# A change to a kernel

A Trainium2 kernel in raw Bass. Each change is traced through the code before it is run; then its result is given, and at the end why.

## The inputs

From the reference program:

~~~python
D_MODEL = 1024
BATCH = 1
SEQ = 256
DEPTH = 2
HY_WIDTH = 768
HY_EMB = 33
HY_FFN = 64
HY_FAST_DECAY_PCT = 0.3
HY_SLOW_DECAY_PCT = 1.5
HY_TARGET = 1e-2
HEAD_DIM = 64
ATT_GROUPS = ((128, 1), (512, 4), (2048, 16))
HEADS_PER_GROUP = 4
N_HEADS = HEADS_PER_GROUP * len(ATT_GROUPS)
ATT_WIDTH = N_HEADS * HEAD_DIM
ATT_OUT = HEADS_PER_GROUP * HEAD_DIM
ROPE_THETA = 10000.0
N_BRANCHES = 2
IN_SPLITS = (3 * HY_WIDTH, ATT_WIDTH, ATT_WIDTH, ATT_WIDTH, D_MODEL, D_MODEL)
IN_COLS = sum(IN_SPLITS)
N_EXPERTS = 16
N_GROUPS = 4
EXPERTS_PER_GROUP = N_EXPERTS // N_GROUPS
TOP_K = 2
D_EXPERT = 512
NORM_EPS = 1e-6
MASK_VALUE = -1e30
kernel_name = "hybrid_hyena_dilated_attn_grouped_moe_encoder"
_drawn_inputs = setup_inputs
def setup_inputs(seed: int = 0) -> dict:
    key = jax.random.key(seed)
    ks = iter(jax.random.split(key, 32))
    def nrm(shape, scale):
        return jax.random.normal(next(ks), shape, jnp.float32) * scale
    D, E, F = D_MODEL, N_EXPERTS, D_EXPERT
    C3 = 3 * HY_WIDTH
    return {
        "x": nrm((BATCH, SEQ, D), 1.0),
        "c": nrm((BATCH, D), 1.0),
        "norm1_g": 1.0 + nrm((DEPTH, D), 0.02),
        "norm2_g": 1.0 + nrm((DEPTH, D), 0.02),
        "w_ada": nrm((DEPTH, D, 6 * D), D ** -0.5),
        "b_ada": nrm((DEPTH, 6 * D), 0.02),
        "w_in": nrm((DEPTH, D, IN_COLS), D ** -0.5),
        "w_sc": nrm((DEPTH, 3, C3), 3 ** -0.5),
        "b_sc": nrm((DEPTH, C3), 0.02),
        "hf_w1": nrm((DEPTH, HY_EMB, HY_FFN), HY_EMB ** -0.5),
        "hf_b1": nrm((DEPTH, HY_FFN), 0.1),
        "hf_w2": nrm((DEPTH, HY_FFN, HY_FFN), HY_FFN ** -0.5),
        "hf_b2": nrm((DEPTH, HY_FFN), 0.1),
        "hf_w3": nrm((DEPTH, HY_FFN, HY_FFN), HY_FFN ** -0.5),
        "hf_b3": nrm((DEPTH, HY_FFN), 0.1),
        "hf_w4": nrm((DEPTH, HY_FFN, 2 * HY_WIDTH), 0.01),
        "hf_freq": 1.0 + nrm((DEPTH, HY_FFN), 0.01),
        "hy_bias": nrm((DEPTH, HY_WIDTH), 0.5),
        "w_br_h": nrm((DEPTH, HY_WIDTH, D), HY_WIDTH ** -0.5),
        "w_br_a": nrm((DEPTH, ATT_OUT, D), ATT_OUT ** -0.5),
        "w_out": nrm((DEPTH, D, D), D ** -0.5),
        "router_w": nrm((D, E), D ** -0.5),
        "router_bias": nrm((E,), 0.01),
        "moe_w1": nrm((DEPTH, E, D, F), D ** -0.5),
        "moe_w3": nrm((DEPTH, E, D, F), D ** -0.5),
        "moe_w2": nrm((DEPTH, E, F, D), F ** -0.5),
        "final_g": 1.0 + nrm((D,), 0.02),
    }
def setup_inputs(seed=0):
    import zlib
    import numpy as np
    out = dict(_drawn_inputs(seed))
    spreads = {}
    factors = {'hf_freq': 8.0, 'final_g': 2.796}
    for name, (base, spread) in spreads.items():
        noise = np.random.default_rng([zlib.crc32(name.encode()), seed]).standard_normal(out[name].shape)
        drawn = base * np.exp(spread * noise) if base else spread * noise
        out[name] = __import__('jax').numpy.asarray(drawn.astype(out[name].dtype))
    for name, factor in factors.items():
        out[name] = (out[name] * factor).astype(out[name].dtype)
    return out
~~~

## The kernel

This version passes the check below. Parts that the changes do not touch are left out, as marked.

~~~python
from collections import deque
from contextlib import ExitStack
import numpy as np
import concourse.bass as bass
from concourse import mybir
F32 = mybir.dt.float32
I32 = mybir.dt.int32
ALU = mybir.AluOpType
ACT = mybir.ActivationFunctionType
AX = mybir.AxisListType
P = 128
D = 1024
# ... lines 13 to 15 left out
ND = D // P
# ... lines 17 to 21 left out
HD = 64
# ... lines 23 to 51 left out
W = 512
# ... lines 53 to 167 left out
def trunk_kernel(nc, t, out):
    with ExitStack() as ctx:
# ... lines 170 to 188 left out
        g1b = wide[:, 2 * 8 * W - D:2 * 8 * W]
# ... lines 190 to 268 left out
        mT = xn[:, :, :].rearrange("p t d -> p (t d)").rearrange("p (k n) -> p k n", k=ND)
        mtmp = region(W)
# ... lines 271 to 309 left out
        fing = g1b
        def hw4(l, b, n):
            rows = slice(l * FFN, (l + 1) * FFN)
# ... lines 313 to 317 left out
        bank = [ctx.enter_context(nc.psum_tensor(f"bank{i}", [P, 512], F32)) for i in range(8)]
# ... lines 319 to 356 left out
        v_chain = sem("v_chain")
# ... lines 358 to 409 left out
        p_wo = sem("p_wo")
        v_wo = sem("v_wo")
# ... lines 412 to 437 left out
        a_actT = sem("a_actT")
        p_selT = sem("p_selT")
        a_selT = sem("a_selT")
        p_down = sem("p_down")
        p_half = sem("p_half")
        v_yS = sem("v_yS")
        p_sc = sem("p_sc")
        v_acc = sem("v_acc")
        def spill_sems(tag):
            return {n: sem(f"{n}_{tag}") for n in (
                "x_in", "x_sel", "x_hg", "x_ahg", "x_vhg", "x_up", "x_sil", "x_act", "x_turn", "x_aturn",
                "x_down", "x_yS", "x_sc", "x_acc")}
        spill = [spill_sems(L) for L in range(DEPTH)]
        def head(L):
            yield from (("ada", b) for b in range(N_EARLY) if L == 0)
            for b in range(8):
                yield "in", b
                if N_EARLY + b < N_LATE:
                    yield "ada", N_EARLY + b
            yield from (("in", 8), ("in", IN_A), ("ada", N_LATE), ("ada", N_LATE + 1), ("in", IN_A + 1))
            for b in range(2):
                if L + 1 < DEPTH:
                    yield "next", b
                yield "brh", b
            for b in range(2):
                if L + 1 < DEPTH:
                    yield "next", 2 + b
                yield "in", IN_A + 2 + b
            yield from (("bra", 0), ("out", 0), ("out", 1))
        loads = []
        for L in range(DEPTH):
            loads += [(L,) + key + (None,) for key in head(L)]
            loads += [(L, "moe", (s, m, e), h) for s in range(STEPS) for m in range(3) for h in range(2)
                      for e in range(max(TILES[s]) + 1)]
        plan = {}
        def place_blocks():
            landings = [0] * len(halves)
            free = [(u, None) for u in range(EXTRA)]
            for key in loads:
                L, kind, b, half = key
                if kind == "moe":
                    if (b, half) == ((0, 0, 0), 0):
                        free = [(u, None) for u in (TABLE, EXTRA, EXTRA + 1, EXTRA + 2)]\
                            + [f for f in free if f[0] < EXTRA] + [(EXTRA + 3, None)]
                        if L + 1 == DEPTH:
                            free.insert(12, (ROWS, None))
                    if (b, half) == ((0, 1, 0), 0):
                        free.append((TAIL, None))
                    u, old = free.pop(0)
                    while (L, u) in LAST and b[0] > LAST[L, u]:
                        u, old = free.pop(0)
                    plan[key] = halves[u], u, landings[u] + 16, [old]
                    free.append((u, key))
                else:
                    at = {u: i for i, (u, _) in enumerate(free)}
                    r = min((r for r in range(RING) if 2 * r in at and 2 * r + 1 in at),
                            key=lambda r: max(at[2 * r], at[2 * r + 1]))
                    olds = [free[at[2 * r + h]][1] for h in range(2)]
                    free = [f for f in free if f[0] // 2 != r]
                    u = 2 * r
                    plan[key] = ring[r], u, landings[u] + 16, olds[:1] if olds[0] == olds[1] else olds
                    free += [(u, key), (u + 1, key)]
                landings[u] += 16
        place_blocks()
        def slot(L, kind, b, half=None):
            space, u, value, _ = plan[L, kind, b, half]
            return space, slot_in[u], value
        def released(L, kind, b, half):
            if kind == "ada":
                return (p_ada, b + 1) if L == 0 and b < N_EARLY else (v_ada, L * N_ADA + b + 1)
            if kind == "next":
                return v_ada, (L + 1) * N_ADA + b + 1
            if kind == "in":
                if b < 4:
                    return p_u, L * NSC + 4 * b + 4
                if b < 7:
                    return p_qk, L * 6 + 2 * b - 7
                return (p_v, L * 3 + (1, 3)[b - 7]) if b < IN_A else (p_gate, L * 8 + 2 * (b - IN_A) + 2)
            if kind == "brh":
                return p_br, L * 8 + 2 * b + 2
# ... lines 518 to 524 stand in the diff
            return (p_up, (L * STEPS + s) * 2 + 1 + m) if m < 2 else (p_down, (L * STEPS + s + 1) * 2)
        def acc(L, n):
            if N_EARLY <= n < N_LATE:
                return acc_main[n % 2]
            return (acc_next if L or n >= N_LATE else acc_start)[n % 2]
        def rate_bank(l, n):
            return filter_bank(l, n) if l else bank[1 + n]
        def spectra_after(L, c):
            u = 2 * (c - FILTER_C)
            return range(u, u + 2) if L == 0 and c >= FILTER_C and u < 8 else ()
        def taps_after(L, c):
            return range(4 + 2 * c, 6 + 2 * c) if L == 0 and c < 2 else ()
        def nyquist_after(L, c):
            return L == 0 and c == FILTER_C + 4
        def taps_in(L, s, spot):
            return range(4 * spot, 4 * spot + 4) if L + 1 < DEPTH and s == TAPS_STEP else ()
        def spectra_in(L, s, spot):
            return range(4 * spot, 4 * spot + 4) if L + 1 < DEPTH and s == SPECTRA_STEP else ()
        def nyquist_in(L, s):
            return L + 1 < DEPTH and s == SPECTRA_STEP + 1
        def filter_bank(L, n):
            return bank[(5, 4 if L else 7)[n]]
        s_settled = sem("s_settled")
        v_ss = sem("v_ss")
        v_rs = sem("v_rs")
        a_xn1 = sem("a_xn1")
        def settle(eng):
            eng.sem_inc(s_settled, 1)
        block = ctx.enter_context(nc.Block())
        @block.sync
        def _(sp):
            sp.dma_start(zpos[0:EMB, :], t["zpos"]).then_inc(s_mlp, 16)
            sp.dma_start(hw1[:, :, :], t["hf_w1"].rearrange("l k n -> k l n")).then_inc(s_mlp, 16)
            for n, name in ((0, "hf_b1"), (3, "hf_freq")):
                sp.dma_start(hrow[n:n + 1, :], t[name].rearrange("(a l) n -> a (l n)", a=1)).then_inc(s_mlp, 16)
            for n in range(2):
                sp.dma_start(rates[32 * n:32 * n + 1, :], t["decay"][n:n + 1, :]).then_inc(s_rates, 16)
            for L, kind, b, half in loads:
                _, u, _, olds = plan[L, kind, b, half]
                dst, landing, _ = slot(L, kind, b, half)
                for old in olds:
                    if old:
                        done, value = released(*old)
                        sp.wait_ge(done, value)
                    elif u == TABLE:
                        sp.wait_ge(p_br, L * 8 + 1)
                    elif u == ROWS:
                        sp.wait_ge(p_br, L * 8 + 8)
                    elif u == TAIL:
                        sp.wait_ge(v_sel, L * STEPS + 2)
                    elif u == EXTRA + 3:
                        sp.wait_ge(v_wo, (L + 1) * 4)
                    elif u >= EXTRA:
                        sp.wait_ge(p_br, L * 8 + 4)
                if kind == "bra":
                    sp.dma_start(dst[:, 0:2 * D].rearrange("p (k f) -> p k f", f=D),
                                 t["w_br_a"][L, :, :].rearrange("(k p) f -> p k f", p=P)).then_inc(landing, 16)
                elif kind == "brh":
                    sp.dma_start(dst[:, 0:NH_CH * W].rearrange("p (k f) -> p k f", f=W),
                                 t["w_br_h"][L, :, b * W:(b + 1) * W].rearrange("(k p) f -> p k f", p=P))\
                      .then_inc(landing, 16)
                elif kind == "moe":
                    s, m, e = b
                    if (m, e, half) == (0, 0, 0) and s >= len(FIXED):
                        if s == len(FIXED):
                            sp.wait_ge(v_order, L + 1)
                            sp.sem_inc(s_settled, 1)
                        experts = [sp.value_load(order_i[0:1, r:r + 1], min_val=0, max_val=NE - 1)
                                   for r in RANKS[s]]
                    elif s < len(FIXED):
                        experts = FIXED[s]
                    name, order = ("moe_w1", "moe_w3", "moe_w2")[m], "(p k) f -> p k f"
                    part = slice(half * (NF if m == 2 else ND) // 2, (half + 1) * (NF if m == 2 else ND) // 2)
                    sp.dma_start(dst.rearrange("p (k f) -> p k f", f=D if m == 2 else FE),
                                 t[name][L, experts[e], :, :].rearrange(order, p=P)[:, part, :]).then_inc(landing, 16)
                else:
                    l = L + (kind == "next")
                    src = {"ada": t["w_ada"], "next": t["w_ada"], "in": t["w_in"], "out": t["w_out"]}[kind]
                    sp.dma_start(dst[:, :].rearrange("p (k f) -> p k f", f=W),
                                 src[l, :, b * W:(b + 1) * W].rearrange("(k p) f -> p k f", p=P)).then_inc(landing, 16)
# ... lines 605 to 610 left out
        def _(pool):
# ... lines 612 to 625 left out
            for L in range(DEPTH):
# ... lines 627 to 637 left out
                for n, g in ((2, g1b), (5, g2b)):
# ... lines 639 to 642 left out
                for j in range(4):
                    half = slice(64 * (j % 2), 64 * (j % 2) + 64)
# ... lines 645 to 660 left out
        def _(pe):
            def mm(dst, lhsT, rhs, start, stop):
                return pe.matmul(dst, lhsT, rhs, start=start, stop=stop, skip_group_check=True)
# ... lines 664 to 666 left out
            def keep_clock_short(b, n):
                for _ in range(n):
                    mm(bank[b][:, 0:P], ident, ident, True, True)
            for L in range(DEPTH):
# ... lines 671 to 741 left out
                if L == 0:
# ... lines 743 to 751 left out
                    for s, w in ((1, hw2), (2, hw3)):
                        pe.wait_ge(a_fh, s)
                        settle(pe)
                        for l in range(DEPTH):
                            rows = slice(l * FFN, (l + 1) * FFN)
# ... lines 757 to 765 left out
                    keep_clock_short(3, 7)
# ... lines 767 to 783 left out
                    keep_clock_short(7, 3)
                    ada_post(3)
                    keep_clock(7, 2)
                    keep_clock_short(7, 2)
                else:
                    keep_clock(6, 12)
                    keep_clock_short(6, 2)
# ... lines 791 to 840 left out
                def conv_back(c):
# ... lines 842 to 845 left out
                    part = slice(c * P, (c + 1) * P)
# ... lines 847 to 889 left out
                def scores(tt):
                    if tt:
                        pe.wait_ge(v_s, L * NT + tt)
                    for xx in range(2):
                        for hh in range(HPG):
                            rows = slice(hh * HALF, (hh + 1) * HALF)
                            mm(bank[hh][:, 0:SEQ], qr[rows, 0, xx, tt * P:(tt + 1) * P], kr[rows, 0, xx, :],
                               xx == 0, xx == 1)
                    for c in range(2):
                        part = slice((2 * tt + c) * CLASS, (2 * tt + c + 1) * CLASS)
                        for g in (1, 2):
                            for xx in range(2):
                                for hh in range(HPG):
                                    rows = slice(hh * HALF, (hh + 1) * HALF)
# ... lines 904 to 914 left out
                def values(u):
                    tt, hh = u // HPG, u % HPG
                    pe.wait_ge(a_pt, L * UNITS + u + 1)
                    rows, cols = slice(hh % 2 * HD, hh % 2 * HD + HD), slice(hh * HD, (hh + 1) * HD)
                    o = hh // 2 * SEQ + tt * P
                    for kt in range(NT):
                        mm(bank[6][rows, o:o + P], v0[:, kt, cols], pT[:, kt * P:(kt + 1) * P], kt == 0, False)
                    for c in range(2):
                        last = mm(bank[6][rows, o + c * CLASS:o + (c + 1) * CLASS], v12[:, 2 * tt + c, cols],
# ... lines 924 to 927 left out
                    if q >= 1 and half == 0:
                        pe.wait_ge(a_gate, L * 8 + 2 * q + tt - 1)
                    for k in range(4 * half, 4 * half + 4):
                        last = mm(bank[(7, 4)[tt]][:, :], hT[:, k, tt * P:(tt + 1) * P], w[:, k, :],
                                  k == 0, k == ND - 1)
                    if half:
                        last.then_inc(p_gate, 1)
                pe.wait_ge(v_sh, 2 * L + 1)
                near_values()
                pe.wait_ge(v_qk, (L + 1) * 6)
                scores(0)
                class_values(0)
                scores(1)
                class_values(1)
                pe.wait_ge(a_v, (L + 1) * 3)
                for u in range(UNITS):
                    turn_prob(u)
                    gate(u // 4, u // 2 % 2, u % 2)
                    values(u)
                    if u in (2, 4):
                        ada_post(N_LATE + (u - 2) // 2)
                    if u == 5:
                        pe.wait_ge(v_sh, 2 * L + 2)
                        pe.wait_ge(v_mod, (L + 1) * 4)
                        mm(bank[1][:, 0:NE], ones, shift_sum, True, True).then_inc(p_sh, 1)
                if L + 1 < DEPTH:
                    ada_post(0, L + 1)
                def branch(q, w, src, ks, o):
                    for tt in range(NT):
                        if q >= 1:
                            pe.wait_ge(v_br, L * 8 + 2 * q + tt - 1)
                        for k in range(ks):
                            last = mm(bank[2 + tt][:, :], src[:, k, tt * P:(tt + 1) * P], w[:, k, o:o + W],
                                      k == 0, k == ks - 1)
                        last.then_inc(p_br, 1)
                for q in range(2):
                    wv = landed("brh", q)[:, 0:NH_CH * W].rearrange("p (k f) -> p k f", f=W)
                    branch(q, wv, x0T, NH_CH, 0)
                    if L + 1 < DEPTH:
                        ada_post(1 + q, L + 1)
                for q in (2, 3):
                    for tt in range(NT):
                        gate(q, tt, 0)
                        gate(q, tt, 1)
                        if L + 1 < DEPTH and (q, tt) == (2, 1):
                            ada_post(3, L + 1)
                wv = landed("bra", 0)[:, 0:2 * D].rearrange("p (k f) -> p k f", f=D)
                pe.wait_ge(a_yat, L + 1)
                branch(2, wv, yatT, 2, 0)
                branch(3, wv, yatT, 2, W)
                for k in range(ND):
                    if k % 4 == 0:
                        pe.wait_ge(v_br, L * 8 + 6 + k // 2)
                    for tt in range(NT):
                        last = pe.transpose(bank[(5, 6, 7, 4)[k // 2]][:, (k % 2) * SEQ + tt * P:(k % 2) * SEQ + (tt + 1) * P],
                                            merged[:, tt, k * P:(k + 1) * P], ident)
                    if k % 2:
                        last.then_inc(p_mt, 1)
                if L + 1 < DEPTH:
                    pe.wait_ge(v_A1, L + 2)
                def turn_x(tt):
                    pe.wait_ge(v_wo, L * 4 + NT + tt + 1)
                    columns = x[:, tt, :].rearrange("p (m k) -> p k m", k=ND)
                    for k in range(ND):
                        last = pe.transpose(bank[4 + 2 * tt + k // 4][:, (k % 4) * P:(k % 4 + 1) * P],
                                            columns[:, k, :], ident)
                        if k % 4 == 3:
                            last.then_inc(p_tr, 1)
                def route(tt):
                    for r in range(2):
                        if r == 0:
                            pe.wait_ge(v_ra, L + 1)
                            pe.wait_ge(v_xT, L * NT + tt + 1)
                        else:
                            pe.wait_ge(a_xT, L * NT + tt + 1)
                        for j in range(4):
                            k = 4 * r + j
                            last = mm(bank[tt][32 * j:32 * j + 32, 0:P], routerA[:, k, :], xT[:, tt, k, :],
                                      r == 0, r == 1)
                    last.then_inc(p_part, 1)
# ... lines 1008 to 1025 stand in the diff
                    last = mm(bank[2][:, tt * NE:(tt + 1) * NE], part[:, tt, :], fold, True, True)
                last.then_inc(p_lg, 1)
                keep_clock(3, 9)
                keep_clock_short(3, 3)
                pe.wait_ge(v_oh, L + 1)
                mm(bank[5][:, 0:2 * NE], tri, rt[oh], True, False)
                mm(bank[5][:, NE:2 * NE], ones, rb[oh][:, 0, :], False, True).then_inc(p_pos, 1)
                mm(bank[6][:, 0:NE], ones, rb[oh][:, 0, :], True, False)
                mm(bank[6][:, 0:NE], ones, rb[oh][:, 1, :], False, True).then_inc(p_pos, 1)
                def gather(s):
                    pe.wait_ge(v_sel, L * STEPS + s + 1)
                    if s >= 2:
                        pe.wait_ge(v_acc, (L * STEPS + s - 2) * 4 + 2)
                    for k in range(ND):
                        for tt in range(NT):
                            last = mm(bank[2 + k // 4][:, (k % 4) * P:(k % 4 + 1) * P], xn[:, tt, k * P:(k + 1) * P],
                                      sel[:, tt, :], tt == 0, tt == NT - 1)
                        if k % 4 == 3:
                            last.then_inc(p_hg, 1)
                def up(s, which):
                    n = L * STEPS + s
                    for k in range(ND):
                        if k % (ND // 2) == 0:
                            ws = []
                            for e in range(max(TILES[s]) + 1):
                                w, landing, value = slot(L, "moe", (s, which, e), k // (ND // 2))
                                pe.wait_ge(landing, value)
                                ws.append(w.rearrange("p (k f) -> p k f", f=FE))
                        if which == 0 and k == 0:
                            pe.wait_ge(a_hg, n + 1)
                        if which == 0 and k == 4:
                            pe.wait_ge(v_hg, n + 1)
                        for j in range(4):
                            last = mm(bank[which][32 * j:32 * j + 32, :], hg[:, k, 32 * j:32 * j + 32],
                                      ws[TILES[s][j]][:, k % (ND // 2), :], k == 0, k == ND - 1)
                        if k == ND // 2 - 1:
                            last.then_inc(p_half, 1)
                    last.then_inc(p_up, 1)
                def turn(s):
                    n = L * STEPS + s
                    pe.wait_ge(v_act, n + 1)
                    for f in range(NF):
                        last = pe.transpose(bank[0][:, f * P:(f + 1) * P], act[:, f::NF], ident)
                    last.then_inc(p_actT, 1)
                    for tt in range(NT):
                        last = pe.transpose(bank[1][:, tt * P:(tt + 1) * P], selg[s % 2][:, tt, :], ident)
                    last.then_inc(p_selT, 1)
                def down(s):
                    n = L * STEPS + s
                    pe.wait_ge(a_actT, n + 1)
                    for part in range(2):
                        ws = []
                        for e in range(max(TILES[s]) + 1):
                            w, landing, value = slot(L, "moe", (s, 2, e), part)
                            pe.wait_ge(landing, value)
                            ws.append(w.rearrange("p (k f) -> p k f", f=D))
                        for h in range(2):
                            for f in range(part * NF // 2, (part + 1) * NF // 2):
                                for j in range(4):
                                    last = mm(bank[6 + h][32 * j:32 * j + 32, :], actT[:, f, 32 * j:32 * j + 32],
                                              ws[TILES[s][j]][:, f % (NF // 2), h * W:(h + 1) * W],
                                              f == 0, f == NF - 1)
                            if part:
                                last.then_inc(p_down, 1)
                        if part == 0:
                            last.then_inc(p_half, 1)
                def scatter(s):
                    n = L * STEPS + s
                    pe.wait_ge(a_selT, n + 1)
                    k = 0
                    for tt in range(NT):
                        for h in range(2):
                            if tt == 0:
                                pe.wait_ge(v_yS, n * 2 + h + 1)
                            if n:
                                pe.wait_ge(v_acc, (n - 1) * 4 + k + 1)
                            if L + 1 < DEPTH and k == 2 and s + 1 == TAPS_STEP - 1:
                                pe.wait_ge(a_dec, (L + 2) * 8)
                            if L + 1 < DEPTH and k == 2 and s + 1 in (TAPS_STEP, TAPS_STEP + 1):
                                pe.wait_ge(v_kt, (L + 1) * 12 + 4 * (s + 2 - TAPS_STEP))
# ... lines 1106 to 1120 left out
                keep_clock_short(7, 2)
# ... lines 1122 to 1187 left out
        def _(sc):
# ... lines 1189 to 1197 left out
            for L in range(DEPTH):
# ... lines 1199 to 1283 left out
                for j in range(4):
                    sc.wait_ge(p_mt, L * 4 + j + 1)
                    sc.activation(mT[:, 2 * j:2 * j + 2, :].rearrange("p k n -> p (k n)"), bank[(5, 6, 7, 4)[j]][:, :], ACT.Copy)\
                      .then_inc(a_mt, 1)
                def square_part(n, tt):
                    sc.wait_ge(v_wo, L * 4 + 2 * n + tt + 1)
# ... lines 1290 to 1400 left out
        def _(dv):
# ... lines 1402 to 1411 left out
            def link(ins):
                count[0] += 1
                ins.then_inc(v_chain, 1)
                dv.wait_ge(v_chain, count[0])
            for L in range(DEPTH):
# ... lines 1417 to 1438 left out
                def ada_gate(n):
                    if n // 2 in (2, 5):
                        g = g1b if n // 2 == 2 else g2b
                        cols = slice((n % 2) * W, (n % 2 + 1) * W)
                        dv.wait_ge(s_gbias, L * 96 + 32)
                        dv.wait_ge(p_mod, L * N_ADA + n + 1)
                        dv.tensor_tensor(g[:, cols], bank[7 if n < N_LATE else 1][:, :], g[:, cols], ALU.add).then_inc(v_mod, 1)
# ... lines 1446 to 1474 left out
                def shift_and_scale(l):
                    dv.wait_ge(p_mod, l * N_ADA + N_EARLY)
                    cols = slice(0, 2 * ND)
                    link(dv.tensor_tensor(modT[:, cols], bank[0 if l else 6][:, cols], bT[:, l, cols], ALU.add))
# ... lines 1479 to 1564 left out
                def second_shift_and_scale():
                    dv.wait_ge(s_gbias, L * 96 + 96)
                    cols = slice(3 * ND, 5 * ND)
                    link(dv.tensor_tensor(modT[:, cols], modT[:, cols], b2[:, L, :, :].rearrange("p a k -> p (a k)"),
# ... lines 1569 to 1594 left out
                def conv_product(u):
# ... lines 1596 to 1601 left out
                    cols = slice(n * HW2, (n + 1) * HW2)
                    zr, zs = bank[2 * (u % 2)][:, 0:HW2], bank[2 * (u % 2) + 1][:, 0:HW2]
                    kx = KX[:, cols] if m == 0 else Kr[:, 1, cols]
                    dv.tensor_tensor(ct[0], zr, Kr[:, m, cols], ALU.mult)
                    dv.tensor_tensor(ct[1], zs, Ks[:, m, cols], ALU.mult)
                    dv.tensor_tensor(ct[2], zr, Ks[:, m, cols], ALU.mult)
                    link(dv.tensor_tensor(ct[3], zs, kx, ALU.mult))
                    dv.tensor_tensor(Kr[:, m, cols], ct[0], ct[1], ALU.subtract)
                    dv.tensor_tensor(Ks[:, m, cols], ct[2], ct[3], ALU.add).then_inc(v_z, 1)
                def conv_out(c):
                    dv.wait_ge(p_y, L * NH_CH + c + 1)
                    even, odd = bank[c % 4][:, 0:FOLD], bank[c % 4][:, FOLD:2 * FOLD]
                    near, far, hyb = zvT[:, c, 0:P], zvT[:, c, P:SEQ], vT[:, R_HYB + c:R_HYB + c + 1]
                    dv.scalar_tensor_tensor(near, near, hyb, even[:, 1:FOLD], ALU.mult, ALU.add)
                    link(dv.scalar_tensor_tensor(far, far, hyb, even[:, P - 1::-1], ALU.mult, ALU.add))
                    dv.tensor_tensor(near, near, odd[:, 1:FOLD], ALU.add)
                    link(dv.tensor_tensor(far, far, odd[:, P - 1::-1], ALU.subtract))
                    dv.tensor_tensor(x0T[:, c, :], x0T[:, c, :], zvT[:, c, :], ALU.mult).then_inc(v_y, 1)
                def softmax(tt):
                    part = slice(tt * HPG, (tt + 1) * HPG)
                    for hh in range(HPG):
                        u = tt * HPG + hh
                        dv.wait_ge(p_s, L * UNITS + u + 1)
                        settle(dv)
                        last = dv.tensor_tensor_reduce(out=prob[:, u, :], in0=bank[hh][:, 0:KEYS], in1=mask[:, tt, :],
                                                       scale=1.0, scalar=-3e38, op0=ALU.add, op1=ALU.max,
                                                       accum_out=stat[:, 0, u:u + 1])
                    link(last)
                    dv.tensor_scalar(stat[:, 2, part], stat[:, 0, part], -SCALE, None, ALU.mult).then_inc(v_s, 1)
                    dv.wait_ge(a_p, L * NT + tt + 1)
                    link(dv.tensor_scalar(stat[:, 1, part], stat[:, 1, part], 1e-30, None, ALU.max))
                    link(dv.reciprocal(stat[:, 3, part], stat[:, 1, part]))
                    for u in range(tt * HPG, (tt + 1) * HPG):
                        dv.tensor_scalar(prob[:, u, :], prob[:, u, :], stat[:, 3, u:u + 1], None, ALU.mult)\
                          .then_inc(v_p, 1)
                dv.wait_ge(v_u, (L + 1) * NSC)
                dv.wait_ge(s_rest, 16 * (N_REST + L))
                rope(0)
                ada_parts(8, 0, 4)
                rope(1)
                conv_product(0)
                conv_product(1)
                ada_parts(8, 4, 8)
                rope(2)
                conv_product(2)
                conv_product(3)
                ada_parts(8, 8, 12)
                rope(3)
                for c in range(4):
                    conv_out(c)
                ada_parts(8, 12, 16)
                rope(4)
                for c in range(4, NH_CH):
                    conv_out(c)
                keep_rows()
                rope(5)
                for tt in range(NT):
                    softmax(tt)
                second_shift_and_scale()
                ada_parts(N_LATE, 0, 2 * ND)
                ada_gate(N_LATE)
                ada_gate(N_LATE + 1)
                def next_sums(first, stop):
                    for n in range(first, stop if L + 1 < DEPTH else first):
                        for k in range(ND):
                            ada_part(n, k, L + 1, "next")
                next_sums(0, 1)
                dv.wait_ge(p_sh, L + 1)
                link(dv.tensor_copy(shift_logit, bank[1][:, 0:NE]))
                next_sums(1, 2)
                for q in range(4):
                    if q == 1:
                        next_sums(2, 3)
                    if q == 2:
                        next_sums(3, N_EARLY)
                        if L + 1 < DEPTH:
                            shift_and_scale(L + 1)
                        link(dv.memset(routerA, 0.0))
                        dv.tensor_tensor(routerA[:, :, 0:NE], router[:, :, :],
                                         A2[:, :].unsqueeze(2).to_broadcast([P, ND, NE]), ALU.mult).then_inc(v_ra, 1)
                    for tt in range(NT):
                        dv.wait_ge(a_gate, L * 8 + 2 * q + tt + 1)
                        dv.wait_ge(p_br, L * 8 + 2 * q + tt + 1)
                        cols = slice((q % 2) * W, (q % 2 + 1) * W)
                        if q < 2:
                            dv.tensor_tensor(merged[:, tt, cols], bank[2 + tt][:, :], sg[:, q % 2, tt, :], ALU.mult)\
                              .then_inc(v_br, 1)
                        else:
# ... lines 1690 to 1697 stand in the diff
                    dv.wait_ge(v_wo, L * 4 + 2 * n + tt + 1)
                def keep_xT(tt):
                    dv.wait_ge(p_tr, L * 8 + 4 + 2 * tt + 1)
                    dv.tensor_copy(xT[:, tt, 0:4, :].rearrange("p k s -> p (k s)"), bank[4 + 2 * tt][:, :])\
                      .then_inc(v_xT, 1)
                add_to_x(0, 0)
                add_to_x(0, 1)
                dv.wait_ge(a_chain, L * 4 + 2)
# ... lines 1706 to 1712 stand in the diff
                dv.tensor_tensor(ss[:, :], ssq[:, 1, :], sse[:, :], ALU.add)
                link(dv.reciprocal(rs[:, :], rs[:, :]))
                link(dv.scalar_tensor_tensor(ss[:, :], ss[:, :], -0.5, rs[:, :], ALU.mult, ALU.mult))
                link(dv.tensor_tensor(ss[:, :], ss[:, :], rs[:, :], ALU.mult))
                link(dv.scalar_tensor_tensor(rs[:, :], ss[:, :], 1.5, rs[:, :], ALU.add, ALU.mult))
                dv.wait_ge(p_lg, L + 1)
                for tt in range(NT):
                    last = dv.scalar_tensor_tensor(rb[logit][:, tt, :], bank[2][:, tt * NE:(tt + 1) * NE],
                                                   rs[:, tt:tt + 1], shift_logit, ALU.mult, ALU.add)
                last.then_inc(v_lg, 1)
                def per_group(r):
                    return r.rearrange("p (a e) -> p a e", e=EPG)
                groups4 = [P, NT * NG, EPG, EPG]
                among = [P, NT, NG, NG]
                dv.wait_ge(a_lg, L + 1)
                link(dv.tensor_tensor(rb[biased], rb[score], rbias[:, :].unsqueeze(1).to_broadcast([P, NT, NE]), ALU.add))
                b3 = per_group(rt[biased])
                link(dv.tensor_tensor(better[0], b3.unsqueeze(2).to_broadcast(groups4),
                                      b3.unsqueeze(3).to_broadcast(groups4), ALU.is_gt))
                link(dv.tensor_tensor(better[1], better[0], upper.unsqueeze(1).to_broadcast(groups4), ALU.mult))
                link(dv.tensor_tensor(better[2], better[1], better[1].rearrange("p a e f -> p a f e"), ALU.subtract))
                link(dv.tensor_reduce(per_group(rt[ahead]), better[2], AX.X, ALU.add))
                link(dv.tensor_tensor(per_group(rt[top]), per_group(rt[ahead]),
                                      two.unsqueeze(1).to_broadcast([P, NT * NG, EPG]), ALU.is_lt))
                link(dv.tensor_tensor(rt[tA], rt[top], rt[biased], ALU.mult))
                link(dv.tensor_reduce(gscore.rearrange("p t g -> p (t g)"), per_group(rt[tA]), AX.X, ALU.add))
                link(dv.tensor_tensor(ahead_g[0], gscore.unsqueeze(2).to_broadcast(among),
                                      gscore.unsqueeze(3).to_broadcast(among), ALU.is_gt))
                link(dv.tensor_tensor(ahead_g[1], ahead_g[0], upper.unsqueeze(1).to_broadcast(among), ALU.mult))
                link(dv.tensor_tensor(ahead_g[2], ahead_g[1], ahead_g[1].rearrange("p t g h -> p t h g"), ALU.subtract))
                link(dv.tensor_reduce(grank, ahead_g[2], AX.X, ALU.add))
                link(dv.tensor_tensor(chosen, grank, once.unsqueeze(1).to_broadcast([P, NT, NG]), ALU.is_lt))
                chosen4 = chosen.rearrange("p t g -> p (t g)").unsqueeze(2).to_broadcast([P, NT * NG, EPG])
                dv.tensor_tensor(per_group(rt[oh]), per_group(rt[top]), chosen4, ALU.mult).then_inc(v_oh, 1)
                dv.wait_ge(v_oh, L + 1)
                mx = stat[:, 7, 0:NT]
                link(dv.tensor_tensor(rt[gate_], rt[oh], rt[score], ALU.mult))
                link(dv.tensor_reduce(mx, rb[gate_], AX.X, ALU.add))
                link(dv.reciprocal(mx, mx))
                link(dv.tensor_tensor(rb[gate_], rb[gate_], mx.unsqueeze(2).to_broadcast([P, NT, NE]), ALU.mult))
                dv.wait_ge(p_pos, L * 2 + 1)
                link(dv.scalar_tensor_tensor(rt[pos_], bank[5][:, 0:NT * NE], 1.0, rt[oh], ALU.add, ALU.mult))
                def first_two(r):
                    return rb[r][:, :, FIRST[0]:FIRST[1] + 1:FIRST[1] - FIRST[0]].unsqueeze(3)\
                        .to_broadcast([P, NT, 2, CAP_FIRST])
                def halves(a):
                    return a.rearrange("p t (j s) -> p t j s", j=2)
                counted = iota[:, 1:CAP_FIRST + 1].unsqueeze(1).unsqueeze(1).to_broadcast([P, NT, 2, CAP_FIRST])
                dv.tensor_tensor(halves(sel), counted, first_two(pos_), ALU.is_equal).then_inc(v_sel, 1)
                dv.wait_ge(v_sel, L * STEPS + 1)
                link(dv.tensor_tensor(halves(selg[0]), halves(sel), first_two(gate_), ALU.mult))
                def select(s):
                    b = s % 2
                    for tt in range(NT):
                        dv.tensor_scalar(selg[b][:, tt, :], iota, where[:, s, tt:tt + 1], token[:, 2, tt:tt + 1],
                                         ALU.is_equal, ALU.mult)
                        last = dv.tensor_scalar(selh[:, tt, :], iota, where[:, s, NT + tt:NT + tt + 1],
                                                token[:, 3, tt:tt + 1], ALU.is_equal, ALU.mult)
                    link(last)
                    link(dv.tensor_tensor(selg[b], selg[b], selh, ALU.add))
                    dv.tensor_scalar(sel, selg[b], 0.0, None, ALU.is_gt).then_inc(v_sel, 1)
                def rows_to_h():
                    for k in range(4, ND):
                        last = dv.tensor_scalar(hg[:, k, :], bank[3][:, (k - 4) * P:(k - 3) * P], A2[:, k:k + 1],
                                                modT[:, 3 * ND + k:3 * ND + k + 1], ALU.mult, ALU.add)
                    return last
                def accumulate(s):
                    n = L * STEPS + s
                    k = 0
                    for tt in range(NT):
                        for h in range(2):
                            cols = slice(h * W, (h + 1) * W)
                            dv.wait_ge(p_sc, n * 4 + k + 1)
                            if n:
                                dv.wait_ge(v_acc, (n - 1) * 4 + k + 1)
                            k += 1
                            dv.tensor_tensor(x[:, tt, cols], x[:, tt, cols], bank[2 + 2 * tt + h][:, :], ALU.add)\
                              .then_inc(v_acc, 1)
                dv.wait_ge(p_hg, L * STEPS * 2 + 2)
                rows_to_h().then_inc(v_hg, 1)
# ... lines 1793 to 1836 left out
                for s in range(STEPS):
# ... lines 1838 to 1859 left out
                    for h in range(2):
                        cols = slice(h * W, (h + 1) * W)
                        dv.wait_ge(p_down, n * 2 + h + 1)
                        dv.tensor_tensor(yS[:, cols], bank[6 + h][:, :], g2b[:, cols], ALU.mult).then_inc(v_yS, 1)
                accumulate(STEPS - 1)
                dv.wait_ge(v_acc, (L + 1) * STEPS * 4)
                with dv.If(over > 0):
# ... lines 1867 to 1870 left out
                    with dv.Fori(0, NE) as e:
                        for b in range(TURNS):
# ... lines 1873 to 1891 left out
                            for h in range(2):
                                cols = slice(h * W, (h + 1) * W)
                                last = dv.tensor_tensor(yS[:, cols], bank[6 + h][:, :], g2b[:, cols], ALU.mult)
                            last.then_inc(X["x_yS"], 1)
                            dv.wait_ge(X["x_sc"], i + 1)
                            for tt in range(NT):
                                for h in range(2):
                                    cols = slice(h * W, (h + 1) * W)
                                    last = dv.tensor_tensor(x[:, tt, cols], x[:, tt, cols],
# ... lines 1901 to 1915 left out
            for tt, h in ((0, 1), (1, 0), (1, 1)):
                cols = slice(h * W, (h + 1) * W)
                dv.scalar_tensor_tensor(xn[:, tt, cols], x[:, tt, cols], rs[:, tt:tt + 1], fing[:, cols],
# ... lines 1919 to 1938 left out
~~~

## The check

Each version is built for the chip and then run in the instruction-level simulator with its race detector on. The run must end, and the outputs must be finite and agree with the reference within bounds. A version can fail by a data race, a semaphore race, a deadlock, NaN or inf, wrong values, a read of memory that it has not written, or a refusal by the build. The simulator fills memory that was never written with NaN and refuses most reads of bytes that still belong to an earlier tile. The race detector takes semaphore waits and drains, with what follows from them, as order. Queue order serves between TensorE's matmuls and transposes, except in the row-tile case below; on another engine it does not order a compute instruction's write after an earlier compute instruction's read, whatever the distance. It also counts as data races, when nothing orders them, two engines on one PSUM bank and 32-partition quadrant, reads included; two matmuls from different row tiles of one tiling mode into one bank and quadrant; and two Pool instructions in which different Q7 cores both read or both write the same 16 partitions, the cores being counted from each operand's start partition. A wait on an engine's compute instruction covers its earlier compute instructions. Most reads of SBUF or PSUM bytes last written under another tensor's name are refused, padding included.

## Change 1, to the kernel above

~~~diff
--- before.py
+++ after.py
@@ -518,7 +518,7 @@
             if kind == "bra":
                 return p_br, L * 8 + 8
             if kind == "out":
-                return p_wo, L * 4 + 2 * b + 2
+                return p_wo, L * 5 + (2, 5)[b]
             s, m, _ = b
             if half == 0:
                 return p_half, (L * STEPS + s) * 3 + m + 1
@@ -1008,18 +1008,25 @@
                 for n in range(2):
                     w = block_of("out", n)
                     for tt in range(NT):
+                        if n == 1 and tt == 1:
+                            break
                         for k in range(ND):
                             if n == 0 and tt == 0 and k % 2 == 0:
                                 pe.wait_ge(a_mt, L * 4 + k // 2 + 1)
-                            if n == 1 and tt == 1 and k == ND // 2:
-                                turn_x(0)
                             last = mm(bank[2 * n + tt][:, :], mT[:, k, tt * P:(tt + 1) * P], w[:, k, :],
                                       k == 0, k == ND - 1)
                         last.then_inc(p_wo, 1)
+                for c in range(2):
+                    if c:
+                        turn_x(0)
+                    cols = slice(c * W // 2, (c + 1) * W // 2)
+                    for k in range(ND):
+                        last = mm(bank[(3, 1)[c]][:, cols], mT[:, k, P:2 * P], w[:, k, cols], k == 0, k == ND - 1)
+                    last.then_inc(p_wo, 1)
                 route(0)
-                keep_clock_short(1, 4)
+                keep_clock_short(3, 4)
                 turn_x(1)
-                keep_clock_short(1, 2)
+                keep_clock_short(3, 2)
                 route(1)
                 for tt in range(NT):
                     pe.wait_ge(a_part, L * NT + tt + 1)
@@ -1690,8 +1697,14 @@
                             link(dv.tensor_tensor(mtmp, bank[2 + tt][:, :], sg[:, q % 2, tt, :], ALU.mult))
                             dv.tensor_tensor(merged[:, tt, cols], merged[:, tt, cols], mtmp, ALU.add).then_inc(v_br, 1)
                             dv.wait_ge(v_br, L * 8 + 2 * q + tt + 1)
+                def add_last_to_x(c):
+                    cols = slice(W + c * W // 2, W + (c + 1) * W // 2)
+                    dv.wait_ge(p_wo, L * 5 + 4 + c)
+                    link(dv.tensor_tensor(mtmp[:, 0:W // 2], bank[(3, 1)[c]][:, c * W // 2:(c + 1) * W // 2], g1b[:, cols],
+                                          ALU.mult))
+                    return dv.tensor_tensor(x[:, 1, cols], x[:, 1, cols], mtmp[:, 0:W // 2], ALU.add)
                 def add_to_x(n, tt):
-                    dv.wait_ge(p_wo, L * 4 + 2 * n + tt + 1)
+                    dv.wait_ge(p_wo, L * 5 + 2 * n + tt + 1)
                     cols = slice(n * W, (n + 1) * W)
                     link(dv.tensor_tensor(mtmp, bank[2 * n + tt][:, :], g1b[:, cols], ALU.mult))
                     dv.tensor_tensor(x[:, tt, cols], x[:, tt, cols], mtmp, ALU.add).then_inc(v_wo, 1)
@@ -1706,7 +1719,9 @@
                 dv.tensor_scalar(sse[:, :], ssq[:, 0, :], EPS, None, ALU.add).then_inc(v_sse, 1)
                 add_to_x(1, 0)
                 keep_xT(0)
-                add_to_x(1, 1)
+                link(add_last_to_x(0))
+                add_last_to_x(1).then_inc(v_wo, 1)
+                dv.wait_ge(v_wo, L * 4 + 4)
                 keep_xT(1)
                 dv.wait_ge(v_sse, L + 1)
                 dv.wait_ge(a_sq, L * 2 + 2)
~~~

### Trace

1. The hunks in order.
- `released("out", b)`: the value on `p_wo` becomes `L * 5 + (2, 5)[b]`.
- PE output projection: the (n=1, tt=1) product leaves the loop. It becomes two column halves, c=0 in bank 3 columns 0:256 and c=1 in bank 1 columns 256:512. `turn_x(0)` sits between them.
- PE clock keepers: `keep_clock_short(1, 4)` and `(1, 2)` become `(3, 4)` and `(3, 2)`.
- DVE: a new `add_last_to_x(c)` reads bank 3 or 1, `g1b`, `mtmp` and `x[:, 1]`. `add_to_x` waits on base `L * 5`.
- DVE call site: `link(add_last_to_x(0))`, then `add_last_to_x(1).then_inc(v_wo, 1)`, then a wait for `v_wo` at `L * 4 + 4`.

2. Counting `p_wo` at L=0: n=0 tt=0 gives 1 and n=0 tt=1 gives 2. n=1 tt=0 gives 3, after which `break` fires before any matmul or increment of tt=1. c=0 gives 4 and c=1 gives 5. DVE waits for 1, 2 and 3 in `add_to_x`, and for 4 and 5 in `add_last_to_x`. At L=1 the values run from 6 to 10, against waits of 6, 7, 8, 9 and 10. Weight block 0 is released at 2 and block 1 at 5, both after their last readers. The counts agree.

3. Counting `v_wo`: three `add_to_x` calls and one increment on `add_last_to_x(1)` make four per layer. `turn_x(0)` wants `L*4 + 3` and `turn_x(1)` wants `L*4 + 4`. The SP wait `(L + 1) * 4` for `EXTRA + 3` still stands after the last read of `mtmp` and `g1b` here. `square_part(1, 1)` would wait for `L*4 + 4`, and the first half-add into `x` is linked before that increment, so all of `x[:, 1]` is covered.

4. Can the PE and DVE lock each other? `turn_x(0)` waits for `add_to_x(1, 0)`, which needs only `p_wo` 3, issued earlier. `keep_xT(0)` needs the first `p_tr` of `turn_x(0)`, which precedes c=1. `add_last_to_x(0)` then finds `p_wo` 4 already issued, and `add_last_to_x(1)` needs 5, which PE issues without needing anything newer than `v_wo` 3. There is no cycle.

5. Is the c=1 write to bank 1 safe? The bank held the n=0 tt=1 product, read by `add_to_x(0, 1)`, whose add raises `v_wo` to 2 after a linked multiply. PE has waited for 3 in `turn_x(0)` before c=1, so that read is finished. The DVE read of bank 1 waits for `p_wo` 5. `route(1)` rewrites bank 1 columns 0:128, but `turn_x(1)` stands before it and waits for `v_wo` 4, after the linked multiply that read bank 1. That closes bank 1.

6. Column halves: c=0 reads `w[:, k, 0:256]` and lands in columns 0:256 of bank 3. c=1 uses 256:512 for both. DVE reads `bank[...][:, c*256:(c+1)*256]` and pairs it with `g1b` and `x` columns 512+256c onward. The shapes are all 128 by 256. Each half begins with `k == 0` as start, in different banks, so neither clears the other's written-bits mid-group. Each DVE multiply has one PSUM input.

7. `mtmp`: `add_to_x(1, 0)` is followed by the visible wait `dv.wait_ge(v_wo, L * 4 + 2 * n + tt + 1)`, so its read is done before the new multiply writes. `link(add_last_to_x(0))` finishes before the second multiply overwrites `mtmp`. Reads of `mtmp` follow linked writes. These close.

8. Bank 3 and the moved clock keepers. `keep_clock_short(3, 4)` runs `mm(bank[b][:, 0:P], ident, ident, True, True)` four times, writing columns 0:128 of bank 3 on all partitions. The c=0 product occupies columns 0:256 of the same bank, and DVE reads it in the multiply of `add_last_to_x(0)`. Does PE wait for that read first?
- PE after c=0: `turn_x(0)` waits for `v_wo` 3, c=1 follows, then `route(0)` waits for `v_ra` 1, `v_xT` 1 and `a_xT` 1, then the keepers issue.
- DVE order: `add_to_x(1, 0)` gives `v_wo` 3, `keep_xT(0)` gives `v_xT` 1, and only then comes `add_last_to_x(0)` with its bank 3 read.
- So `v_wo` 3 and `v_xT` 1 are both raised by instructions before the read. `v_ra` is older still. The link after the read raises only `v_chain`, which the printed PE lines never wait for.
- The first DVE signal after the read that PE awaits is `v_wo` 4, in `turn_x(1)`, which stands after the four keepers.

9. Could `a_xT` carry the order? The ScalarE lines that raise it are left out. Its job for tt=0 is the other half of `xT`, from the bank `turn_x(0)` filled; that needs `p_tr`, not `add_last_to_x(0)`. If ScalarE had first waited for `v_wo` 4, as `square_part(1, 1)` does, the order would exist. Nothing printed shows this.

10. The old form compares thus: bank 3 held the pending (1, 1) product while the keepers wrote bank 1, whose read was covered by `v_wo` 2. In the new form the keepers write the bank whose read is pending. The later `keep_clock_short(3, 2)` follows `turn_x(1)` and is covered by `v_wo` 4.

11. The consequence: a TensorE write and a VectorE read share one bank and its quadrants, with overlapping columns and no order. The Trainium skill's PSUM page says such a meeting raises `PSUM_COLLISION`, and that guarding must be by bank and quadrant. If the identity products land first, 128 columns of the projection are also lost and values go wrong, but the detector meets the missing order on any timing.

12. Weighing: counters, halves, bank 1, `mtmp` and slot release all hold. The fault is `keep_clock_short(3, 4)` against the bank 3 read of `add_last_to_x(0)`, met first in layer 0. The remaining doubt is the unseen raise of `a_xT`. The forecast is a data race.

Verdict before the run: it fails with a data race (chance of passing: 8 in 100).

### Result

The version failed with a data race.

~~~text
PsumBankConflict: PSUM bank conflict (core 0): PE WRITE(bank3) and the earlier DVE READ(bank3) both use PSUM bank 3, partitions 0-31, and nothing orders them: the earlier instruction is DVE instruction #364 and engine PE is only synchronized with DVE instructions through #363.
Prior Instruction I-7461 : DVE TensorTensor wait:S[p_wo]>=4 out=[dt.float32@area_set+2048:[[6656, 128], [1, 256]]] in=[dt.float32@bank3_set:[[512, 128], [1, 256]], dt.float32@wide_set+7680:[[10241, 128], [1, 256]]] op=AluOpType.mult  update:S[v_chain]++1
Current Instruction I-2356 :  PE Matmult out=[dt.float32@bank3_set:[[512, 128], [1, 128]]] in=[dt.float32@cst_set:[[3336, 128], [1, 128]], dt.float32@cst_set:[[3336, 128], [1, 128]]] start_tensor_calc=True stop_tensor_calc=True tile_size=(128, 128) tile_position=(0, 0) 
~~~

## Trying a fix

Step 8 found it: I-2356, the identity matmul of `keep_clock_short(3, 4)`, meets DVE #364, the bank 3 multiply behind `p_wo` 4, while PE covers only #363. The keepers need a bank already read; bank 2 is, by `v_wo` 3 in `turn_x(0)`, whereas bank 1 now holds c=1.

~~~diff
--- before.py
+++ after.py
@@ -1025,5 +1025,5 @@
                     last.then_inc(p_wo, 1)
                 route(0)
-                keep_clock_short(3, 4)
+                keep_clock_short(2, 4)
                 turn_x(1)
                 keep_clock_short(3, 2)
~~~

Bank 2 was last read by the linked multiply of `add_to_x(1, 0)`, before `v_wo` 3, for which `turn_x(0)` waits. The logits later overwrite its columns with start set, before DVE reads them behind `p_lg`. `keep_clock_short(3, 2)` stays, since `turn_x(1)` waits for `v_wo` 4. No count or space changes. The remaining risk is a left-out reader of bank 2 or a second fault hidden by the first. Chance of passing: 90 in 100.

The patched version passed the check.

The pass bears out bank 2; it was not run on a chip. The patch cures the fault with no added wait and keeps all of the change but the first keepers' move to bank 3. The same four products placed after `turn_x(1)` would also be ordered, but would no longer fill its wait. "The logits later overwrite its columns" is too wide: the keepers write columns 0:128, the logits 0:32, all that DVE then reads.

## Why change 1 failed

The deciding rule is the check's and that of the Trainium skill's PSUM page: accesses by two engines to one bank and quadrant need an order, whatever the columns. Before the change `keep_clock_short(1, 4)` wrote a bank whose read stood before `v_wo` 2, and the pending product lay in bank 3. By that page an overlap on a chip raises `PSUM_COLLISION` and the reader mostly gets wrong data, so the fault is not only the check's; it was not run on a chip.

The trace in hindsight. The forecast was right, with the right cause. Step 8 decided it, by placing both `v_wo` 3 and `v_xT` before the bank 3 read and `v_wo` 4 after the keepers. Step 9 left a doubt over the left-out ScalarE lines that raise `a_xT`. The message settles it: PE was synchronized with DVE only up to the instruction before the read, so `a_xT` carried no order past it. Steps 2, 3, 5 and 7 hold, and the pass of the patched version agrees with them.

To carry over. When filler matmuls are moved to another PSUM bank, find the accesses of other engines, reads and writes, to the bank and quadrants that the filler writes. Each must be ordered before or after the filler by a wait, a drain or what follows from them, whatever the columns. A read of an earlier product whose columns the filler overwrites must be ordered before the filler.
